# A change to a kernel

A Trainium2 kernel in raw Bass. Each change is traced through the code before it is run; then its result is given, and at the end why.

## The inputs

From the reference program:

~~~python
D_MODEL = 1024
BATCH = 1
SEQ = 512
DEPTH = 1
D_FF = 2816
ROPE_THETA = 10000.0
NORM_EPS = 1e-6
Q_BLOCK = 128
H_A = 8
Q_LORA = 384
KV_LORA = 256
D_NOPE = 64
D_ROPE_A = 32
D_V_A = 64
H_IDX = 8
D_IDX = 32
TOPK_MAX = 256
DIL_PAIRS = ((128, 1), (512, 4), (2048, 16))
N_GROUPS_B = 3
H_B = 4
D_HEAD_B = 64
N_MOD = 9
COLS = (Q_LORA, KV_LORA, D_ROPE_A, D_IDX, H_IDX, 3 * N_GROUPS_B * H_B * D_HEAD_B, 2 * D_MODEL)
D_IN = sum(COLS)
WIDTH_A = H_A * D_V_A
WIDTH_B = H_B * D_HEAD_B
D_MIX = D_MODEL
EPS = 1e-6
MLA_HEADS = 8
MLA_QK_NOPE = 64
MLA_QK_ROPE = 32
MLA_QK_DIM = MLA_QK_NOPE + MLA_QK_ROPE
MLA_V_DIM = 64
MLA_Q_RANK = 256
MLA_KV_RANK = 128
MLA_WIDTH = MLA_HEADS * MLA_V_DIM
ATTN_BLOCK = 128
RET_HEADS = 8
RET_HEAD_DIM = 64
RET_WIDTH = RET_HEADS * RET_HEAD_DIM
RET_CHUNK = 128
IN_SPLITS = (
    MLA_Q_RANK,
    MLA_KV_RANK,
    MLA_QK_ROPE,
    RET_WIDTH, RET_WIDTH, RET_WIDTH, RET_WIDTH,
)
IN_COLS = sum(IN_SPLITS)
PEER_HEADS = 8
PEER_N_KEYS = 128
def setup_inputs(seed=0):
    out = dict(first_inputs(seed))
    for name, value in second_inputs(seed + 1).items():
        if name != "x":
            out[name + "_2"] = value
    return out
def setup_inputs(seed=0):
    import zlib
    import numpy as np
    out = dict(_drawn_inputs(seed))
    spreads = {}
    factors = {'g_pre_ffn2': 2.712,
     'g_post_ffn2': 3.287,
     'g_q_norm_2': 8.0,
     'g_kv_norm_2': 5.061,
     'g_ret_norm_2': 18.271,
     'g_final_2': 7.821,
     'g_norm2_2': 5.245}
    for name, (base, spread) in spreads.items():
        noise = np.random.default_rng([zlib.crc32(name.encode()), seed]).standard_normal(out[name].shape)
        drawn = base * np.exp(spread * noise) if base else spread * noise
        out[name] = __import__('jax').numpy.asarray(drawn.astype(out[name].dtype))
    for name, factor in factors.items():
        out[name] = (out[name] * factor).astype(out[name].dtype)
    return out
~~~

## The kernel

This version passes the check below. Parts that the changes do not touch are left out, as marked.

~~~python
from contextlib import ExitStack
import numpy as np
import concourse.bass as bass
from concourse import mybir
F32 = mybir.dt.float32
F32R = mybir.dt.float32r
I32 = mybir.dt.int32
U32 = mybir.dt.uint32
ALU = mybir.AluOpType
ACT = mybir.ActivationFunctionType
AX = mybir.AxisListType
P = 128
S = 512
D = 1024
TT = S // P
# ... lines 16 to 22 left out
QL, KVL, NOPE, ROPE_A, DV = 384, 256, 64, 32, 64
HEADS = 8
IDX = 32
# ... lines 26 to 34 left out
DQ = NOPE + ROPE_A
# ... lines 36 to 57 left out
        at = sum(x.shape[1] for x in parts)
# ... lines 59 to 95 left out
        self.eng, self.sem, self.n = eng, sem, 0
# ... lines 97 to 102 left out
    nc.scalar.activation(stat, stat, ACT.Sqrt, scale=1.0 / n, bias=b.const("eps")).then_inc(rooted, 1)
class Bufs:
    def __init__(self, nc):
        self.nc, self.sems = nc, []
    def sem(self, name):
        self.sems.append(self.nc.alloc_semaphore(name))
        return self.sems[-1]
    def split_pair(self, own, name, chunks):
        return [own.enter_context(self.nc.sbuf_tensor(f"{name}_{part}", [P, chunks, S], F32R)) for part in ("hi", "lo")]
# ... lines 112 to 115 left out
def mm(nc, out, lhsT, rhs, start, stop):
    return nc.tensor.matmul(out, lhsT, rhs, start=start, stop=stop, skip_group_check=True)
def warm_up(nc, b, n):
    for _ in range(n):
        mm(nc, b.ps[:, 7, :], b.const("identity"), b.const("decay_mask"), True, True)
# ... lines 121 to 128 left out
        self.before, self.dmas_before = 0, 0
# ... lines 130 to 138 left out
        for at, k, src in srcs:
            w = src.shape[-1]
            sp.dma_start(self.raw[:, j, at:at + k * w].rearrange("p (k n) -> p k n", k=k), src).then_inc(self.arrived[j], 16)
    def round(self, act, n, j, dmas, width=SLOT, first=False):
# ... lines 143 to 146 left out
    def rest(self, dve, n, j, width=SLOT):
# ... lines 148 to 173 left out
            def _(sp):
                sp.dma_start(pos_i[0:TT, :], d["positions"].rearrange("a (i p) -> (a i) p", p=P)).then_inc(pos_in, 16)
                sp.dma_start(pos_i[TT:2 * TT, :],
                             d["positions_2"].rearrange("a (i p) -> (a i) p", p=P)).then_inc(pos_in, 16)
                sp.dma_start(b.consts[:, :], d["const_pack"][:, 0:CONSTS["keys"][0]]).then_inc(const_in, 16)
                prefetch(sp, range(0, 1))
                sp.wait_ge(vec_in, 16 * n_vec_dma)
                prefetch(sp, range(1, EARLY_SLOTS))
# ... lines 182 to 200 left out
            def _(pe):
                pe.wait_ge(const_in, 16)
                pe.wait_ge(pos_float, 1)
                ident = b.const("identity")
                nc.tensor.transpose(b.ps[:, 0, 0:2 * TT], pos_rows[:, :], ident[0:2 * TT, 0:2 * TT]).then_inc(cols_up, 1)
                pe.wait_ge(vec_in, 16 * n_vec_dma)
                nc.tensor.transpose(b.ps[:, 1, 0:NVEC], vec_rows[:, :], ident[0:NVEC, 0:NVEC]).then_inc(cols_up, 1)
                nc.tensor.transpose(b.ps[:, 2, 0:NMOD], bias_rows[:, :], ident[0:NMOD, 0:NMOD]).then_inc(cols_up, 1)
# ... lines 209 to 239 left out
MOD_W = 512
# ... lines 241 to 244 left out
def add_chunk(nc, b, dve, w, acc, c_at, part, before, terms=DC):
# ... lines 246 to 255 left out
        ins = mm(nc, ps[:, bass.ds(col + q, 1)], acc[:, q * P:(q + 1) * P], b.const("ones")[:, 0:1], True, True)
# ... lines 257 to 263 left out
    src, at = (d["w_mod"], n) if n < EARLY_1 else (d["w_ada_2"], n - EARLY_1)
# ... lines 265 to 270 left out
    N = EARLY_1 + EARLY_2
    with ExitStack() as own:
        acc = own.enter_context(nc.sbuf_tensor("mod_acc", [P, 2, MOD_W], F32))
        part = b.sem("mod_part")
# ... lines 275 to 279 left out
            def _(sp):
                sp.dma_start(b.x[:, :, :], d["x"].rearrange("a (i p) n -> p (a i) n", p=P)).then_inc(x_in, 16)
                for n in range(NSLOT, N):
                    sp.wait_ge(summed, n - NSLOT + 1)
                    load_early(sp, d, w, w_in, n)
                sp.wait_ge(x_in, 16)
# ... lines 286 to 301 left out
            def _(pe):
                for n in range(N):
                    pe.wait_ge(w_in[n % NSLOT], 16 * (n // NSLOT + 1))
                    for q in range(MOD_COLS):
                        for k in range(ON_DVE, DC):
                            c = (0 if n < EARLY_1 else DC) + k
                            mm(nc, b.ps[:, 1, n * MOD_COLS + q:n * MOD_COLS + q + 1],
                               w[:, n % NSLOT, k, q * P:(q + 1) * P], b.silu_c[:, c:c + 1], k == ON_DVE, k == DC - 1)
                    pe.wait_ge(part, (n + 1) * ON_DVE)
                    sum_columns(nc, b, acc[:, n % 2, :], b.ps[:, 0, :], n * MOD_COLS).then_inc(summed, 1)
# ... lines 312 to 315 left out
        flat = b.rows[:, :, :].rearrange("p a n -> p (a n)").rearrange("p (k n) -> p k n", n=MOD_W)
# ... lines 317 to 319 left out
        self.part = b.sem("late_part")
        self.summed = b.sem("late_summed")
        self.out = b.sem("late_out")
    def load(self, sp, block, c, j, at, first=False):
# ... lines 324 to 327 left out
    def add(self, dve, block, c, j, pair, first=False):
# ... lines 329 to 339 left out
        for block, lo, hi, at in ((0, 0, LATE_1, EARLY_1 * MOD_COLS),
                                  (1, LATE_1, LATE_1 + LATE_2, NMOD1 + EARLY_2 * MOD_COLS)):
# ... lines 342 to 347 left out
    N = LATE_1 + LATE_2
# ... lines 349 to 380 left out
            def _(pe):
                for c in (N - 2, N - 1):
                    late.sums(pe, c, c % 2)
                for n in range(12):
                    pe.wait_ge(diag_ready, n + 1)
                    if n >= 2:
                        pe.wait_ge(row_out, n - 1)
                    mm(nc, b.ps[:, 1 + n % 2, :], b.const("ones"), diag[:, n % 2, :, :].rearrange("p a c -> p (a c)"),
                       True, True).then_inc(row_up, 1)
            @block.scalar
            def _(act):
                for n in range(12):
                    act.wait_ge(row_up, n + 1)
                    nc.scalar.activation(b.rows[:, n // 2, (n % 2) * 512:(n % 2) * 512 + 512], b.ps[:, 1 + n % 2, :],
                                         ACT.Copy).then_inc(row_out, 1)
# ... lines 396 to 418 left out
            def _(sp):
                for n in range(2):
                    load(sp, n)
# ... lines 422 to 511 left out
        def _(sp):
            for m in range(2):
                job_slot(ws, sp, next_jobs, m)
        @block.scalar
        def _(act):
            for src, hi, _lo in chunks:
                nc.scalar.activation(hi, src, ACT.Copy).then_inc(hi_done, 1)
            for m in range(2):
                job_round(ws, act, next_jobs, m)
        @block.vector
        def _(dve):
            for n, (src, hi, lo) in enumerate(chunks):
                dve.wait_ge(hi_done, n + 1)
                nc.vector.tensor_tensor(lo, src, hi, ALU.subtract)
            for m in range(2):
                job_rest(ws, dve, next_jobs, m)
def gate_up_slot(ws, sp, n, j, wg, wu, at, first=False):
    cols = bass.ds(at, P)
    ws.load(sp, n, j, [(0, DC, wg[:, :, cols]), (DC * P, DC, wu[:, :, cols])], first)
def stage_swiglu(nc, b, tag, wg, wu, w_down, h_hi, h_lo, ws, late=None):
# ... lines 532 to 562 left out
                    def beside(at, j, first=False):
                        if late:
                            late.load(sp, part, at + c0, j, (at + (EARLY_2 if part else EARLY_1)) * MOD_W, first)
# ... lines 566 to 704 left out
        ws = WeightStream(nc, b, own, tag, own.enter_context(nc.sbuf_tensor(f"{tag}_w_raw", [P, 2, SLOT], F32)))
        wg = w_gate.rearrange("a (k p) n -> p (a k) n", p=P)
        wu = w_up.rearrange("a (k p) n -> p (a k) n", p=P)
        ws.first = [(32, SLOT)] * 2
# ... lines 709 to 714 left out
class ProjectWeights:
# ... lines 716 to 722 left out
    def load(self, sp, n):
        src, nk = self.sources[n]
        sp.dma_start(self.w[:, n % 2, 0:nk, 0:src.shape[-1]],
                     src.rearrange("(k p) n -> p k n", p=P)).then_inc(self.w_in[n % 2], 16)
def stage_project(nc, b, tag, jobs, weights, ropes=(), copies=(), beside=None):
    slots, w, w_in = 2, weights.w, weights.w_in
    with ExitStack() as own:
        tmp = own.enter_context(nc.sbuf_tensor(f"{tag}_tmp", [P, 4, 256], F32))
        multiplied = b.sem(f"{tag}_multiplied")
        def rope(dve, q):
            n, x1, x2, cos, sin, _d = ropes[q]
# ... lines 734 to 750 left out
        with nc.Block() as block:
            @block.sync
            def _(sp):
                for n in range(slots, len(jobs)):
                    sp.wait_ge(up, (n - slots + 1) * TT)
                    weights.load(sp, n)
            @block.tensor
            def _(pe):
                for n, (src, nk, lhsT, _s) in enumerate(jobs):
                    width = src.shape[-1]
# ... lines 761 to 770 left out
            def _(act):
                for n, (src, _n, _l, stores) in enumerate(jobs):
                    for i in acts:
                        act.wait_ge(up, n * TT + i + 1)
                        for dst, ps in stores(i, b.ps[:, (n % 2) * TT + i, 0:src.shape[-1]]):
                            ins = nc.scalar.activation(dst, ps, ACT.Copy)
                        ins.then_inc(out_act, 1)
# ... lines 778 to 796 left out
                def _(pool):
                    for dst, src in copies:
                        nc.gpsimd.tensor_copy(dst, src)
def job_slot(ws, sp, jobs, m):
    HALF = DC // 2
    src = jobs[m // 2][0].rearrange("(k p) n -> p k n", p=P)
# ... lines 803 to 811 left out
        ws = WeightStream(nc, b, inner, tag, inner.enter_context(nc.sbuf_tensor(f"{tag}_w_raw", [P, 2, SLOT], F32)))
        jobs = jobs_of(h)
        ws.first = [(16, DC // 2 * jobs[0][0].shape[-1])] * 2
        stage_norm_turn(nc, b, f"{tag}_nt", scale_at, shift_at, *h, prefetch=(ws, lambda sp, n: job_slot(ws, sp, jobs, n)),
                        post_row=post_row)
        stage_project_split(nc, b, tag, jobs, ws, ropes=ropes, norms=norms, norms_after=norms_after)
def stage_project_split(nc, b, tag, jobs, ws, add_row=None, ropes=(), norms=(), norms_after=0):
    HALF = DC // 2
    with ExitStack() as own:
# ... lines 821 to 824 left out
        stat = own.enter_context(nc.sbuf_tensor(f"{tag}_stat", [P, max(1, len(norms)), TT], F32))
# ... lines 826 to 829 left out
        inverted = b.sem(f"{tag}_inverted")
        n_slots = 2 * len(jobs)
        width = [job[0].shape[-1] for job in jobs]
# ... lines 833 to 837 left out
        def rope(dve, q):
# ... lines 839 to 851 left out
            nc.vector.tensor_tensor(x2, tmp(2), tmp(3), ALU.add).then_inc(rotated, 1)
# ... lines 853 to 855 left out
        def norm_roots(act):
            act.wait_ge(out_act, 2 * (norms_after + 1))
            act.wait_ge(out_dve, 2 * (norms_after + 1))
            for n, (t, w) in enumerate(norms):
                for i in range(TT):
                    if n:
                        act.wait_ge(squares, (n - 1) * TT + i + 1)
                    nc.scalar.activation(b.tok[:, i, 512:512 + w], t(i), ACT.Square,
                                         accum_out=stat[:, n, i:i + 1]).then_inc(squares, 1)
            for n, (t, w) in enumerate(norms):
                root_mean(nc, b, act, stat[:, n, :], w, squares, TT * len(norms), rooted)
        def norm_scale(dve):
            for n, (t, w) in enumerate(norms):
                dve.wait_ge(rooted, n + 1)
                nc.vector.reciprocal(stat[:, n, :], stat[:, n, :]).then_inc(inverted, 1)
                dve.wait_ge(inverted, n + 1)
# ... lines 872 to 887 left out
            def _(sp):
                for m in range(first, n_slots):
                    job_slot(ws, sp, jobs, m)
            @block.scalar
            def _(act):
                for m in range(n_slots + 2):
                    if first <= m < n_slots:
                        job_round(ws, act, jobs, m)
                    if m >= 2 and m % 2 == 0 and add_row is None:
                        evacuate(act, m // 2 - 1, (0, 2), lambda dst, ps: nc.scalar.activation(dst, ps, ACT.Copy), out_act)
                    if norms and m == 2 * norms_after + 3:
                        norm_roots(act)
# ... lines 900 to 919 left out
                def _(pool):
                    for n in range(len(jobs)):
                        at = slice(n * 512, (n + 1) * 512)
                        for i in range(TT):
                            pool.wait_ge(out_dve, n * TT + i + 1)
                            nc.gpsimd.tensor_tensor(b.x[:, i, at], b.x[:, i, at], b.tok[:, i, at], ALU.add)
# ... lines 926 to 942 left out
def stage_turn(nc, b, tag, jobs, prefetch=None):
# ... lines 944 to 947 left out
    with nc.Block() as block:
        if prefetch:
            @block.sync
            def _(sp):
                prefetch(sp)
        @block.tensor
        def _(pe):
            ident = b.const("identity")
            for n, (src, f, _d, _s) in enumerate(jobs):
                if n >= NB:
                    pe.wait_ge(out_act if n % 2 == 0 else out_dve, (n - NB) // 2 + 1)
                for i in range(TT):
                    ins = nc.tensor.transpose(b.ps[0:f, n % NB, i * P:(i + 1) * P], src(i), ident)
                ins.then_inc(turned, 1)
        @block.scalar
        def _(act):
            for n, (_src, f, dst, scale) in enumerate(jobs):
                if n % 2 == 0:
                    act.wait_ge(turned, n + 1)
                    nc.scalar.activation(dst, b.ps[0:f, n % NB, :], ACT.Copy,
                                         scale=1.0 if scale is None else scale).then_inc(out_act, 1)
        @block.vector
        def _(dve):
            for n, (_src, f, dst, scale) in enumerate(jobs):
                if n % 2:
                    dve.wait_ge(turned, n + 1)
                    if scale is None:
                        ins = nc.vector.tensor_copy(dst, b.ps[0:f, n % NB, :])
# ... lines 976 to 1083 stand in the diff
    with ExitStack() as own:
        neg = own.enter_context(nc.sbuf_tensor(f"{tag}_neg", [P, 2, width], F32))
        prob = own.enter_context(nc.sbuf_tensor(f"{tag}_prob", [P, 4, width], F32))
        prob_t = own.enter_context(nc.sbuf_tensor(f"{tag}_prob_t", [P, 4, width], F32))
        neg_max = own.enter_context(nc.sbuf_tensor(f"{tag}_neg_max", [P, N], F32))
        total = own.enter_context(nc.sbuf_tensor(f"{tag}_total", [P, N], F32))
        inverse = own.enter_context(nc.sbuf_tensor(f"{tag}_inverse", [P, N], F32))
        scores_up = b.sem(f"{tag}_pair_scores_up")
        biased = b.sem(f"{tag}_biased")
        exp_done = b.sem(f"{tag}_exp_done")
        inverted = b.sem(f"{tag}_inverted")
        scaled = b.sem(f"{tag}_scaled")
        prob_up = b.sem(f"{tag}_prob_turned")
        prob_out = b.sem(f"{tag}_prob_t_out")
        values_up = b.sem(f"{tag}_pair_values_up")
        value_out = b.sem(f"{tag}_value_out")
        flat = b.ps[:, :, :].rearrange("p k n -> p (k n)")
        size = [bias.shape[-1] for _p, bias, _v, _d in items]
        def turn_ps(n):
            return flat[:, 2048:2048 + size[n]]
        def score_ps(n):
            return flat[:, (n % 2) * 1024:(n % 2) * 1024 + size[n]]
        def value_ps(n):
            at = DV * (n % 2)
            return b.ps[at:at + DV, 6 + n % 2, 0:P]
        with nc.Block() as block:
            @block.tensor
            def _(pe):
                ident = b.const("identity")
                def scores(p):
                    if p >= 1:
                        pe.wait_ge(biased, 2 * p)
                    for one, two in zip(items[2 * p][0], items[2 * p + 1][0]):
                        for n, (col, cols, lhsT, rhs) in ((2 * p, one), (2 * p + 1, two)):
                            ins = mm(nc, score_ps(n)[:, col:col + cols], lhsT, rhs, True, True)
                    ins.then_inc(scores_up, 1)
                def turn(n):
                    pe.wait_ge(scaled, n + 1)
                    if n >= 1:
                        pe.wait_ge(prob_out, n)
                    for k in range(size[n] // P):
                        ins = nc.tensor.transpose(turn_ps(n)[:, k * P:(k + 1) * P], prob[:, n % 4, k * P:(k + 1) * P], ident)
                    ins.then_inc(prob_up, 1)
                def values(p):
                    pe.wait_ge(prob_out, 2 * p + 2)
                    if p >= 1:
                        pe.wait_ge(value_out, 2 * p)
                    for k in range(size[2 * p] // P):
                        for n in (2 * p, 2 * p + 1):
                            ins = mm(nc, value_ps(n), items[n][2][k], prob_t[:, n % 4, k * P:(k + 1) * P], k == 0,
                                     k == size[n] // P - 1)
                    ins.then_inc(values_up, 1)
                for p in range(NP + 2):
                    if p < NP:
                        scores(p)
                    if 0 <= p - 1 < NP:
                        turn(2 * p - 2)
                    if p >= 2:
                        values(p - 2)
                    if 0 <= p - 1 < NP:
                        turn(2 * p - 1)
            @block.vector
            def _(dve):
                if bias_in:
                    dve.wait_ge(bias_in, 16)
                for p in range(NP + 1):
                    for n in (2 * p, 2 * p + 1):
                        if p < NP:
                            dve.wait_ge(scores_up, p + 1)
                            if n >= 2:
                                dve.wait_ge(exp_done, n - 1)
                            nc.vector.tensor_tensor_reduce(neg[:, n % 2, 0:size[n]], score_ps(n), items[n][1], -scale, 3e38,
                                                           ALU.add, ALU.min, neg_max[:, n:n + 1]).then_inc(biased, 1)
                    if p >= 1:
                        n = 2 * p - 2
                        dve.wait_ge(prob_up, n + 1)
                        if p >= 3:
                            dve.wait_ge(values_up, p - 2)
                        nc.vector.tensor_copy(prob_t[:, n % 4, 0:size[n]], turn_ps(n)).then_inc(prob_out, 1)
                    for n in (2 * p, 2 * p + 1):
                        if p < NP:
                            dve.wait_ge(exp_done, n + 1)
                            nc.vector.reciprocal(inverse[:, n:n + 1], total[:, n:n + 1]).then_inc(inverted, 1)
                            dve.wait_ge(inverted, n + 1)
# ... lines 1168 to 1172 left out
            def _(act):
                for p in range(NP + 2):
                    for n in (2 * p, 2 * p + 1):
                        if p < NP:
                            act.wait_ge(biased, n + 1)
                            if n >= 4:
                                act.wait_ge(prob_up, n - 3)
                            nc.scalar.activation(prob[:, n % 4, 0:size[n]], neg[:, n % 2, 0:size[n]], ACT.Exp, bias=neg_max[:, n:n + 1],
                                                 scale=-1.0, accum_out=total[:, n:n + 1]).then_inc(exp_done, 1)
                    if 0 <= p - 1 < NP:
                        n = 2 * p - 1
                        act.wait_ge(prob_up, n + 1)
                        if p >= 3:
                            act.wait_ge(values_up, p - 2)
                        nc.scalar.activation(prob_t[:, n % 4, 0:size[n]], turn_ps(n), ACT.Copy).then_inc(prob_out, 1)
                    if p >= 2:
                        for n in (2 * p - 4, 2 * p - 3):
                            act.wait_ge(values_up, p - 1)
                            nc.scalar.activation(items[n][3], value_ps(n), ACT.Copy).then_inc(value_out, 1)
def stage_index_scores(nc, b, q_idx_t, k_idx_t, w_idx, score):
    FILL = -1e37
    items = [(i, h) for i in range(1, TT) for h in range(HEADS)]
    with ExitStack() as own:
# ... lines 1196 to 1199 left out
        with nc.Block() as block:
            @block.tensor
            def _(pe):
                for n, (i, h) in enumerate(items):
                    if n >= 4:
                        pe.wait_ge(relu_done, n - 3)
                    at = 32 * (h % 4)
                    mm(nc, b.ps[:, n % 4, 0:(i + 1) * P], q_idx_t[at:at + 32, h // 4, i * P:(i + 1) * P],
                       k_idx_t[at:at + 32, 0:(i + 1) * P], True, True).then_inc(up, 1)
            @block.scalar
            def _(act):
                for n, (i, h) in enumerate(items):
                    act.wait_ge(up, n + 1)
                    if n >= 2:
                        act.wait_ge(added, n - 1)
                    nc.scalar.activation(relu[:, n % 2, 0:(i + 1) * P], b.ps[:, n % 4, 0:(i + 1) * P], ACT.Relu,
                                         scale=(IDX * HEADS) ** -0.5).then_inc(relu_done, 1)
            @block.vector
            def _(dve):
# ... lines 1219 to 1229 left out
                dve.wait_ge(added, len(items))
# ... lines 1231 to 1233 left out
class Selection:
    def __init__(self, nc, b, own, score):
        self.nc, self.score, self.done = nc, score, 0
        self.best = own.enter_context(nc.sbuf_tensor("idx_best", [P, 2, 8], F32))
        self.link = Chain(None, b.sem("select_chain"))
    def rounds(self, dve, count):
# ... lines 1240 to 1243 left out
        for _ in range(min(count, (TT - 1) * EACH - self.done)):
# ... lines 1245 to 1251 left out
def stage_gated_up(nc, b, d, parts, h, o_a, o_b, z, ws, next_jobs):
# ... lines 1253 to 1256 left out
    with ExitStack() as own:
# ... lines 1258 to 1261 left out
        part = b.tok[:, 2:4, :].rearrange("p j (g n) -> p j g n", g=2)
# ... lines 1263 to 1267 left out
        with nc.Block() as block:
# ... lines 1269 to 1302 left out
            def _(act):
                for src, hi, _lo in chunks:
                    nc.scalar.activation(hi, src, ACT.Copy).then_inc(split_hi, 1)
# ... lines 1306 to 1308 left out
                for m in range(DC):
# ... lines 1310 to 1321 left out
                    nc.scalar.activation(z[0][:, m, :], part[:, j, 0, :], ACT.Copy).then_inc(z_hi_done, 1)
                job_round(ws, act, next_jobs, 1)
            @block.vector
            def _(dve):
                for n, (src, hi, lo) in enumerate(chunks):
                    dve.wait_ge(split_hi, n + 1)
                    nc.vector.tensor_tensor(lo, src, hi, ALU.subtract).then_inc(split_lo, 1)
# ... lines 1329 to 1346 left out
            def _(pool):
                for m in range(DC):
                    z_m = part[:, m % 2, 0, :]
                    pool.wait_ge(read, 2 * (m + 1))
                    nc.gpsimd.tensor_tensor(z_m, z_m, part[:, m % 2, 1, :], ALU.add).then_inc(z_sum, 1)
                    pool.wait_ge(z_sum, m + 1)
                    pool.wait_ge(z_hi_done, m + 1)
                    nc.gpsimd.tensor_tensor(z[1][:, m, :], z_m, z[0][:, m, :], ALU.subtract).then_inc(z_done, 1)
# ... lines 1355 to 1364 left out
        score_up = b.sem("ret_score_up")
# ... lines 1366 to 1373 left out
        inverted = b.sem("ret_inverted")
# ... lines 1375 to 1378 left out
        def score_ps(j, half):
            return b.ps[:, 2 * (j % 2) + half, 0:S - j * P]
        with nc.Block() as block:
            @block.sync
            def _(sp):
                at = CONSTS["head_mean"][0]
                sp.dma_start(heads[:, :], const_pack[:, at:at + 2 * P]).then_inc(heads_in, 16)
            @block.tensor
            def _(pe):
                def scores(p, tiles):
                    for j in tiles:
                        for half in range(2):
                            n = p * 2 * TT + 2 * j + half
                            at = DH * half
                            if n >= 4:
                                pe.wait_ge(masked, n - 3)
                            mm(nc, score_ps(j, half), k_t[at:at + DH, p, j * P:(j + 1) * P], q_t[at:at + DH, p, j * P:S],
                               True, True).then_inc(score_up, 1)
                def values(p):
                    pe.wait_ge(masked, (p + 1) * 2 * TT)
                    if p >= 2:
                        pe.wait_ge(normed, p - 1)
                    for j in range(TT):
                        for half in range(2):
                            h, at = 2 * p + half, DH * half
                            ins = mm(nc, b.ps[at:at + DH, 4 + p % 2, j * P:S], v[:, j, h * DH:(h + 1) * DH],
                                     kept[:, p % 2, half, j, 0:S - j * P], j == 0, j == TT - 1)
                    ins.then_inc(y_up, 1)
# ... lines 1407 to 1493 left out
def stage_peer(nc, b, d, h, out):
# ... lines 1495 to 1533 left out
    feat = b.feat[:, :, :].rearrange("p a n -> p (a n)")
# ... lines 1535 to 1559 left out
    with ExitStack() as own:
        def sb(name, shape, dt=F32):
            return own.enter_context(nc.sbuf_tensor(name, shape, dt))
# ... lines 1563 to 1615 left out
        exp_done = b.sem("peer_exp_done")
# ... lines 1617 to 1649 left out
        with nc.Block() as block:
# ... lines 1651 to 1765 left out
            def _(dve):
# ... lines 1767 to 1943 left out
                for i in range(ND):
# ... lines 1945 to 1947 left out
                    nc.vector.tensor_tensor(b.x[:, i, :], b.x[:, i, :], b.tok[:, i, :], ALU.add).then_inc(added, 1)
# ... lines 1949 to 1952 left out
            def _(act):
                def u_round(n):
# ... lines 1955 to 1959 left out
                    nc.scalar.activation(u_hi[:, n % 2, :, :].rearrange("p k c -> p (k c)"),
                                         u_raw[:, n // 2 % 2, n % 2, :, :].rearrange("p k c -> p (k c)"),
                                         ACT.Copy).then_inc(u_hi_done, 1)
                def v_round(m):
# ... lines 1964 to 1966 left out
                    nc.scalar.activation(v_hi[:, m % 2, :], v_raw[m // 2 % 2][:, m % 2, :], ACT.Copy).then_inc(v_hi_done, 1)
                def w_round(m):
# ... lines 1969 to 1971 left out
                    nc.scalar.activation(w_hi[:, m % 2, :], slots[(KEPT + m) % NS], ACT.Copy).then_inc(w_hi_done, 1)
# ... lines 1973 to 1979 left out
                def q_cols(g):
# ... lines 1981 to 1983 left out
                    nc.scalar.activation(q_ring[:, g % 4, :], b.ps[:, 6 + g % 2, :], ACT.Copy).then_inc(q_out, 1)
                def score_cols(g):
                    act.wait_ge(s_up, g + 1)
                    nc.scalar.activation(s[:, :, g, :], b.ps[:, g % 2, :].rearrange("p (i k) -> p i k", i=TT),
                                         ACT.Copy).then_inc(s_out, 1)
                def list_cols(i):
                    act.wait_ge(list_up, i + 1)
                    nc.scalar.activation(lists_t[:, i, :, :].rearrange("p a t -> p (a t)"), b.ps[:, 4, 0:3 * P],
                                         ACT.Copy).then_inc(list_out, 1)
                def exps(i):
                    act.wait_ge(routed, whole_at[i])
                    nc.scalar.activation(lists[:, i % 2, 2, :], lists[:, i % 2, 2, :], ACT.Exp).then_inc(exp_done, 1)
                def gate_cols(n):
# ... lines 1997 to 2004 left out
                    nc.scalar.activation(dst, b.ps[:, gate_banks[n % 4], :].rearrange("p (t k) -> p t k", t=BATCH),
                                         ACT.Copy).then_inc(gate_out, 1)
                    if q == PER_CHUNK - 1:
# ... lines 2008 to 2012 left out
                        nc.scalar.activation(near, stage[c % 2][:, KEPT:KEPT + QUAD, :], ACT.Copy).then_inc(gate_near, 1)
                u_round(0)
                u_round(1)
                nc.scalar.activation(iota_ps, b.const("iota"), ACT.Copy).then_inc(keys_up, 1)
                act.wait_ge(sub_up, 1)
                nc.scalar.activation(sub_keys_t.rearrange("p g k -> p (g k)"), b.ps[:, 5, 0:2 * P],
                                     ACT.Copy).then_inc(sub_out, 1)
# ... lines 2020 to 2026 left out
                nc.scalar.activation(keys_ps, keys[:, :], ACT.Copy).then_inc(keys_up, 1)
# ... lines 2028 to 2050 left out
                def square(n, i):
                    act.wait_ge(added, n + 1)
                    nc.scalar.activation(feat[:, i * D:(i + 1) * D], b.x[:, i, :], ACT.Square,
                                         accum_out=b.stat[:, i:i + 1]).then_inc(squares, 1)
                    act.wait_ge(squares, n + 1)
                    nc.scalar.activation(b.stat[:, i:i + 1], b.stat[:, i:i + 1], ACT.Sqrt, scale=1.0 / D,
                                         bias=b.const("eps")).then_inc(rooted, 1)
# ... lines 2058 to 2075 left out
            def _(pe):
                ident = b.const("identity")
# ... lines 2078 to 2111 left out
                def sums_of(m):
# ... lines 2113 to 2115 left out
                    for i in range(ND):
                        tok = slice(i * P, (i + 1) * P)
# ... lines 2118 to 2175 left out
def cols3(t, i, c0, heads, width):
    return t[:, i, c0:c0 + heads * width].rearrange("p (h c) -> p h c", c=width)
def job_ropes(b, n, t, c0, heads, pos, decay=None, width=DH, at=0, half=DH // 2, table=ROPE_A // 2):
    out = []
    for i in range(TT):
        v = cols3(t, i, c0, heads, width)
        cos = b.cos[:, pos * TT + i, table:table + half].unsqueeze(1).to_broadcast([P, heads, half])
        sin = b.sin[:, pos * TT + i, table:table + half].unsqueeze(1).to_broadcast([P, heads, half])
        factors = decay and (v, b.const(decay)[:, i * HEADS:(i + 1) * HEADS].unsqueeze(2).to_broadcast([P, HEADS, DH]))
        out.append((n, v[:, :, at:at + half], v[:, :, at + half:at + 2 * half], cos, sin, factors))
    return out
def shared_ropes(b, n, t, c0, pos):
    half = ROPE_A // 2
    at = slice(pos * TT, (pos + 1) * TT)
    return [(n, t[:, :, c0:c0 + half], t[:, :, c0 + half:c0 + 2 * half], b.cos[:, at, 0:half], b.sin[:, at, 0:half], None)]
def mixer_one(nc, b, d):
# ... lines 2192 to 2200 stand in the diff
        with ExitStack() as dil:
            qk = dil.enter_context(nc.sbuf_tensor("dil_qk", [P, TT, 2 * HQ * DH], F32))
            v = dil.enter_context(nc.sbuf_tensor("dil_v", [P, TT, HQ * DH], F32))
            def jobs_of(h):
                def plain(k, i):
                    return h[0][:, k, i * P:(i + 1) * P], h[1][:, k, i * P:(i + 1) * P]
                def strided(k, r):
                    return h[0][:, k, r:S:TT], h[1][:, k, r:S:TT]
                jobs = []
                for n in range(3):
                    at = C_QKV + 512 * n
                    jobs.append((w_in[:, at:at + 512], plain,
                                 lambda i, ps, n=n: [(qk[:, i, 512 * n:512 * n + 512], ps)]))
                for at, w in ((0, 512), (512, C_QKV - 512)):
                    jobs.append((w_in[:, at:at + w], plain, lambda i, ps, at=at, w=w: [(lat[:, i, at:at + w], ps)]))
# ... lines 2216 to 2227 left out
            with ExitStack() as att:
                qk_t = att.enter_context(nc.sbuf_tensor("dil_qk_t", [P, HQ, S], F32))
                bias = att.enter_context(nc.sbuf_tensor("dil_bias", [P, TT, S + 2 * P], F32))
                bias_in = b.sem("dil_bias_in")
                with ExitStack() as index:
# ... lines 2233 to 2239 left out
                    def load_first(sp):
                        weights.load_first(sp)
                        sp.dma_start(bias[:, :, :], d["dilated_bias"].rearrange("p (r n) -> p r n", r=TT)).then_inc(bias_in, 16)
# ... lines 2243 to 2256 left out
                items = []
# ... lines 2258 to 2275 left out
        with ExitStack() as dsa:
            q_t = dsa.enter_context(nc.sbuf_tensor("dsa_q_t", [DQ, HEADS, S], F32))
            k_t = dsa.enter_context(nc.sbuf_tensor("dsa_k_t", [DQ, HEADS, S], F32))
            v = dsa.enter_context(nc.sbuf_tensor("dsa_v", [P, TT, HEADS * DV], F32))
            with ExitStack() as prep:
# ... lines 2281 to 2298 left out
                jobs.append((w_uk, 2, from_kv,
                             lambda i, ps: [(cols3(kk, i, 0, HEADS, DQ)[:, :, 0:NOPE],
                                             ps.rearrange("p (h c) -> p h c", c=NOPE))]))
                jobs.append((w_uv, 2, from_kv, lambda i, ps: [(v[:, i, :], ps)]))
                ropes = []
                for n in range(2):
                    ropes += job_ropes(b, n, q, 384 * n, 384 // DQ, 0, None, DQ, NOPE, ROPE_A // 2, 0)
                copies = [(cols3(kk, i, 0, HEADS, DQ)[:, :, NOPE:DQ],
                           lat[:, i, C_KR:C_KR + ROPE_A].unsqueeze(1).to_broadcast([P, HEADS, ROPE_A])) for i in range(TT)]
                stage_project(nc, b, "uq1", jobs, weights, ropes, copies, lambda dve, n: selection.rounds(dve, (4, 4, 5, 3, 0)[n + 1]))
                jobs = []
                for src, dst in ((q, q_t), (kk, k_t)):
# ... lines 2311 to 2319 stand in the diff
        ws.before, ws.dmas_before, ws.first = 2 * DC, 32 * DC, True
        jobs = output_jobs(b, d["w_o"].rearrange("a k n -> (a k) n"), z)
        with ExitStack() as gated:
# ... lines 2323 to 2351 stand in the diff
        y_t = b.tok[:, :, :].rearrange("p i (a n) -> p (i a) n", n=S)
        lat = mix.enter_context(nc.sbuf_tensor("latents2", [P, TT, C2_RET], F32))
        with ExitStack() as heads:
            rq = heads.enter_context(nc.sbuf_tensor("ret_q", [P, TT, RW], F32))
            rk = heads.enter_context(nc.sbuf_tensor("ret_k", [P, TT, RW], F32))
            rv = heads.enter_context(nc.sbuf_tensor("ret_v", [P, TT, RW], F32))
            rg = heads.enter_context(nc.sbuf_tensor("ret_g", [P, TT, RW], F32))
            def jobs_of(h):
                def plain(k, i):
                    return h[0][:, k, i * P:(i + 1) * P], h[1][:, k, i * P:(i + 1) * P]
                jobs = []
                for n, t in enumerate((rq, rk, rv, rg)):
                    at = C2_RET + n * RW
                    jobs.append((w_in[:, at:at + RW], plain, lambda i, ps, t=t: [(t[:, i, :], ps)]))
# ... lines 2366 to 2371 left out
            with ExitStack() as ret:
                q_t = ret.enter_context(nc.sbuf_tensor("ret_q_t", [P, 4, S], F32))
                k_t = ret.enter_context(nc.sbuf_tensor("ret_k_t", [P, 4, S], F32))
# ... lines 2375 to 2379 left out
        with ExitStack() as mla:
            q_t = mla.enter_context(nc.sbuf_tensor("mla_q_t", [DQ, HEADS, S], F32))
            k_t = mla.enter_context(nc.sbuf_tensor("mla_k_t", [DQ, HEADS, S], F32))
            v = mla.enter_context(nc.sbuf_tensor("mla_v", [P, TT, HEADS * DV], F32))
            with ExitStack() as prep:
# ... lines 2385 to 2410 left out
                for n in range(2):
                    ropes += job_ropes(b, n, q, 384 * n, 384 // DQ, 1, None, DQ, NOPE, ROPE_A // 2, 0)
                copies = [(cols3(kk, i, 0, HEADS, DQ)[:, :, NOPE:DQ],
                           lat[:, i, C2_KR:C2_KR + ROPE_A].unsqueeze(1).to_broadcast([P, HEADS, ROPE_A]))
# ... lines 2415 to 2417 left out
                for src, dst in ((q, q_t), (kk, k_t)):
                    jobs += [(lambda i, h=h, src=src: src[:, i, h * DQ:(h + 1) * DQ], DQ, dst[:, h, :], None)
                             for h in range(HEADS)]
                stage_turn(nc, b, "mlaqk", jobs)
            with ExitStack() as att:
                bias = att.enter_context(nc.sbuf_tensor("mla_bias", [P, S + P], F32))
                with nc.Block() as block:
                    @block.vector
# ... lines 2426 to 2432 stand in the diff
        jobs = output_jobs(b, d["w_out_2"].rearrange("a k n -> (a k) n"), y)
        stage_split(nc, b, "y_split", [(y_t, *y)], ws, jobs)
        stage_project_split(nc, b, "o2", jobs, ws, add_row=3)
def peer(nc, b, d, out):
    with ExitStack() as own:
        h = b.split_pair(own, "query_h", DC)
        stage_norm_turn(nc, b, "nt5", 4, 12, *h, keep_tokens=b.tok[:, TT - 1, :])
        stage_peer(nc, b, d, h, out)
def build_program(nc, d, out, upto=99):
    b = Bufs(nc)
    b.n_freq = ROPE_A // 2 + DH // 2
    with ExitStack() as ctx:
        def sb(name, shape, dt=F32):
            return ctx.enter_context(nc.sbuf_tensor(name, shape, dt))
        b.consts = sb("consts", [P, CONSTS["keys"][0]])
        b.x = sb("residual", [P, TT, D])
        b.tok = sb("tok", [P, TT, D])
        b.feat = sb("feat", [P, DC, S])
# ... lines 2451 to 2460 left out
        b.ps = ctx.enter_context(nc.psum_tensor("ps", [P, 8, 512], F32))
        def const(name):
            at, n = CONSTS[name]
            return b.consts[:, at:at + n]
        b.const = const
# ... lines 2466 to 2514 left out
~~~

## The check

Each version is built for the chip and then run in the instruction-level simulator with its race detector on. The run must end, and the outputs must be finite and agree with the reference within bounds. A version can fail by a data race, a semaphore race, a deadlock, NaN or inf, wrong values, a read of memory that it has not written, or a refusal by the build. The simulator fills memory that was never written with NaN and refuses most reads of bytes that still belong to an earlier tile.

## Change 1, to the kernel above

~~~diff
--- before.py
+++ after.py
@@ -976,108 +976,6 @@
                     else:
                         ins = nc.vector.tensor_scalar(dst, b.ps[0:f, n % NB, :], scale, None, ALU.mult)
                     ins.then_inc(out_dve, 1)
-def stage_attention(nc, b, tag, items, width, scale, beside=None):
-    N = len(items)
-    with ExitStack() as own:
-        neg = own.enter_context(nc.sbuf_tensor(f"{tag}_neg", [P, 2, width], F32))
-        prob = own.enter_context(nc.sbuf_tensor(f"{tag}_prob", [P, 2, width], F32))
-        prob_t = own.enter_context(nc.sbuf_tensor(f"{tag}_prob_t", [P, 2, width], F32))
-        neg_max = own.enter_context(nc.sbuf_tensor(f"{tag}_neg_max", [P, N], F32))
-        total = own.enter_context(nc.sbuf_tensor(f"{tag}_total", [P, N], F32))
-        inverse = own.enter_context(nc.sbuf_tensor(f"{tag}_inverse", [P, N], F32))
-        score_up = b.sem(f"{tag}_score_up")
-        biased = b.sem(f"{tag}_biased")
-        exp_done = b.sem(f"{tag}_exp_done")
-        prob_up = b.sem(f"{tag}_prob_turned")
-        prob_out = b.sem(f"{tag}_prob_t_out")
-        inverted = b.sem(f"{tag}_inverted")
-        value_up = b.sem(f"{tag}_value_up")
-        value_out = b.sem(f"{tag}_value_out")
-        flat = b.ps[:, :, :].rearrange("p k n -> p (k n)")
-        def score_ps(n):
-            return flat[:, (n % 2) * 1024:(n % 2) * 1024 + 1024]
-        turn_ps = flat[:, 2048:3072]
-        def value_ps(n):
-            return b.ps[:, 6 + n % 2, 0:DV]
-        with nc.Block() as block:
-            @block.tensor
-            def _(pe):
-                ident = b.const("identity")
-                def scores(n):
-                    if n >= 2:
-                        pe.wait_ge(biased, n - 1)
-                    for col, lhsT, rhs in items[n][0]:
-                        ins = mm(nc, score_ps(n)[:, col:col + rhs.shape[-1]], lhsT, rhs, True, True)
-                    ins.then_inc(score_up, 1)
-                def turn(n):
-                    pe.wait_ge(exp_done, n + 1)
-                    if n >= 1:
-                        pe.wait_ge(prob_out, n)
-                    for k in range(items[n][2] // P):
-                        ins = nc.tensor.transpose(turn_ps[:, k * P:(k + 1) * P], prob[:, n % 2, k * P:(k + 1) * P], ident)
-                    ins.then_inc(prob_up, 1)
-                def values(n):
-                    pe.wait_ge(prob_out, n + 1)
-                    if n >= 2:
-                        pe.wait_ge(value_out, n - 1)
-                    rhs = items[n][3]
-                    for k in range(len(rhs)):
-                        ins = mm(nc, value_ps(n), prob_t[:, n % 2, k * P:(k + 1) * P], rhs[k], k == 0, k == len(rhs) - 1)
-                    ins.then_inc(value_up, 1)
-                for n in range(N + 2):
-                    if n == 1 and not beside:
-                        warm_up(nc, b, 8)
-                    if n < N:
-                        scores(n)
-                    if 0 <= n - 1 < N:
-                        turn(n - 1)
-                    if 0 <= n - 2:
-                        values(n - 2)
-            @block.vector
-            def _(dve):
-                for n in range(N + 1):
-                    if n < N:
-                        _p, bias, w, _v, _d = items[n]
-                        dve.wait_ge(score_up, n + 1)
-                        if n >= 2:
-                            dve.wait_ge(exp_done, n - 1)
-                        nc.vector.tensor_tensor_reduce(neg[:, n % 2, 0:w], score_ps(n)[:, 0:w], bias, -scale, 3e38,
-                                                       ALU.add, ALU.min, neg_max[:, n:n + 1]).then_inc(biased, 1)
-                        if beside:
-                            beside(dve, n)
-                    if n >= 1:
-                        m = n - 1
-                        dve.wait_ge(exp_done, m + 1)
-                        nc.vector.reciprocal(inverse[:, m:m + 1], total[:, m:m + 1]).then_inc(inverted, 1)
-                        if m % 2 == 0:
-                            w = items[m][2]
-                            dve.wait_ge(prob_up, m + 1)
-                            if m >= 2:
-                                dve.wait_ge(value_up, m - 1)
-                            nc.vector.tensor_copy(prob_t[:, m % 2, 0:w], turn_ps[:, 0:w]).then_inc(prob_out, 1)
-            @block.scalar
-            def _(act):
-                for n in range(N + 2):
-                    if n < N:
-                        w = items[n][2]
-                        act.wait_ge(biased, n + 1)
-                        if n >= 2:
-                            act.wait_ge(prob_up, n - 1)
-                        nc.scalar.activation(prob[:, n % 2, 0:w], neg[:, n % 2, 0:w], ACT.Exp, bias=neg_max[:, n:n + 1],
-                                             scale=-1.0, accum_out=total[:, n:n + 1]).then_inc(exp_done, 1)
-                    m = n - 1
-                    if 0 <= m < N and m % 2 == 1:
-                        w = items[m][2]
-                        act.wait_ge(prob_up, m + 1)
-                        if m >= 2:
-                            act.wait_ge(value_up, m - 1)
-                        nc.scalar.activation(prob_t[:, m % 2, 0:w], turn_ps[:, 0:w], ACT.Copy).then_inc(prob_out, 1)
-                    m = n - 2
-                    if m >= 0:
-                        act.wait_ge(value_up, m + 1)
-                        act.wait_ge(inverted, m + 1)
-                        nc.scalar.activation(items[m][4], value_ps(m), ACT.Copy,
-                                             scale=inverse[:, m:m + 1]).then_inc(value_out, 1)
 def stage_attention_pairs(nc, b, tag, items, width, scale, bias_in=None, beside=None):
     N = len(items)
     NP = N // 2
@@ -2192,9 +2090,11 @@
     w_in = d["w_in"].rearrange("a k n -> (a k) n")
     HQ = GRP * HB
     with ExitStack() as mix:
+        words = b.tok[:, :, :].rearrange("p i n -> p (i n)")
+        at_of = (0, 3 * D, 3 * D + S)
+        last_at = (768, 896, 1408, 512)
         latents = mix.enter_context(ExitStack())
         lat = latents.enter_context(nc.sbuf_tensor("latents", [P, TT, C_QKV], F32))
-        oa_t = b.tok[:, 0:2, :].rearrange("p a (c n) -> p (a c) n", n=S)
         score = b.tok[:, 0:2, :].rearrange("p a (c n) -> p (a c) n", n=S)
         selection = Selection(nc, b, latents, score)
         ob_t = b.tok[:, 2, :].rearrange("p (c n) -> p c n", n=S)
@@ -2311,9 +2211,12 @@
                     jobs += [(lambda i, h=h, src=src: src[:, i, h * DQ:(h + 1) * DQ], DQ, dst[:, h, :], None)
                              for h in range(HEADS)]
                 stage_turn(nc, b, "dsaqk", jobs)
-            latent_attention(nc, b, "dsa", q_t, k_t, v,
-                             lambda i: score[:, i, 0:(i + 1) * P] if i else b.const("causal_bias"), oa_t,
-                             lambda dve, n: selection.rounds(dve, 1 if n % 4 < 3 else 0))
+            def oa(part, k, i):
+                at = at_of[k] + i * P if k < 3 else last_at[i]
+                return words[part:part + DV, at:at + P]
+            latent_pairs(nc, b, "dsa", q_t, k_t, v,
+                         lambda i: score[:, i, 0:(i + 1) * P] if i else b.const("causal_bias"), oa,
+                         lambda dve, p: selection.rounds(dve, 1))
         latents.close()
         z = b.split_pair(mix, "z", DC)
         ws = WeightStream(nc, b, mix, "gated", b.feat_slots)
@@ -2323,29 +2226,21 @@
             h = b.split_pair(gated, "gated_h", DC)
             o_a = b.split_pair(gated, "branch_a", 4)
             o_b = b.split_pair(gated, "branch_b", 2)
-            stage_gated_up(nc, b, d, [(b.feat, *h), (oa_t, *o_a), (ob_t, *o_b)], h, o_a, o_b, z, ws, jobs)
+            branch_a = [(src.rearrange("p (k n) -> p k n", n=n), o_a[0][:, k:k + kn, c:c + n], o_a[1][:, k:k + kn, c:c + n])
+                        for src, n, k, kn, c in ((words[:, 0:S], S, 0, 1, 0), (words[:, 3 * D:4 * D], S, 1, 2, 0),
+                                                 (words[:, 768:1024], 256, 3, 1, 0), (words[:, 1408:1536], P, 3, 1, 256),
+                                                 (words[:, 512:640], P, 3, 1, 384))]
+            stage_gated_up(nc, b, d, [(b.feat, *h), *branch_a, (ob_t, *o_b)], h, o_a, o_b, z, ws, jobs)
         stage_project_split(nc, b, "o1", jobs, ws)
-def latent_attention(nc, b, tag, q_t, k_t, v, bias, o_t, beside=None):
-    with ExitStack() as own:
-        o = own.enter_context(nc.sbuf_tensor(f"{tag}_o", [P, TT, HEADS * DV], F32))
-        items = []
-        for i in range(TT):
-            for h in range(HEADS):
-                w = (i + 1) * P
-                items.append(([(0, q_t[:, h, i * P:w], k_t[:, h, 0:w])], bias(i), w,
-                              [v[:, k, h * DV:(h + 1) * DV] for k in range(i + 1)], o[:, i, h * DV:(h + 1) * DV]))
-        stage_attention(nc, b, tag, items, S, DQ ** -0.5, beside)
-        stage_turn(nc, b, f"{tag}o", [(lambda i, n=n: o[:, i, n * P:(n + 1) * P], P, o_t[:, n, :], None)
-                                      for n in range(4)])
-def latent_pairs(nc, b, tag, q_t, k_t, v, bias, o_t):
+def latent_pairs(nc, b, tag, q_t, k_t, v, bias, o_t, beside=None):
     items = []
     for i in range(TT):
         for h in range(HEADS):
             w = (i + 1) * P
             at = DV * (h % 2)
             items.append(([(0, w, q_t[:, h, i * P:w], k_t[:, h, 0:w])], bias(i),
-                          [v[:, k, h * DV:(h + 1) * DV] for k in range(i + 1)], o_t[at:at + DV, h // 2, i * P:w]))
-    stage_attention_pairs(nc, b, tag, items, S, DQ ** -0.5)
+                          [v[:, k, h * DV:(h + 1) * DV] for k in range(i + 1)], o_t(at, h // 2, i)))
+    stage_attention_pairs(nc, b, tag, items, S, DQ ** -0.5, beside=beside)
 def mixer_two(nc, b, d):
     w_in = d["w_in_2"].rearrange("a k n -> (a k) n")
     with ExitStack() as mix:
@@ -2426,7 +2321,8 @@
                     def _(dve):
                         nc.vector.memset(bias[:, 0:S - P], 0.0)
                         nc.vector.tensor_copy(bias[:, S - P:S], b.const("causal_bias"))
-                latent_pairs(nc, b, "mla", q_t, k_t, v, lambda i: bias[:, S - (i + 1) * P:S], y_t[:, 0:4, :])
+                latent_pairs(nc, b, "mla", q_t, k_t, v, lambda i: bias[:, S - (i + 1) * P:S],
+                             lambda at, k, i: y_t[at:at + DV, k, i * P:(i + 1) * P])
         y = b.split_pair(mix, "y", DC)
         ws = WeightStream(nc, b, mix, "o2", b.feat_slots)
         ws.first = True
~~~

### Trace

1. The diff, in order.
 - It deletes `stage_attention`: its SBUF buffers, its semaphores, and its use of PSUM banks 0-3 (scores), 4-5 (turn) and 6-7 (values).
 - In `mixer_one` it adds `words` (flat `b.tok`, 4096 words), `at_of` and `last_at`, and drops `oa_t`.
 - The DSA call becomes `latent_pairs` with destination function `oa`. Its `beside` is now `selection.rounds(dve, 1)` per pair.
 - `stage_gated_up` gets five `branch_a` pieces in place of one `oa_t`.
 - `latent_attention` is deleted. `latent_pairs` takes a callable `o_t` and a `beside`.
 - The `mla` call passes a lambda for its destination.

2. Removed waits. Every wait in `stage_attention` guarded buffers that existed only in that function. The "dsao" `stage_turn` goes with it, and its input `o` goes too. The printed lines show no other caller. A use of `oa_t` inside 2216-2275 cannot be seen.

3. The pair machinery at DSA shapes. N = 32, NP = 16, width 512. `size[n]` is 128, 256, 384 or 512, and both members of a pair share i.
 - Scores go to `flat[:, 0:512]` and `flat[:, 1024:1536]` (banks 0 and 2), the turn to bank 4, values to banks 6 and 7.
 - p=0: `scores(0)` has no wait. DVE reduces n=0 and n=1, so `biased` reaches 2. ACT takes both exps, so `exp_done` reaches 2. DVE inverts and, in unseen lines, must raise `scaled`.
 - p=1: `scores(1)` waits `biased` 2, then `turn(0)` waits `scaled` 1. DVE copies, `prob_out` = 1, and `turn(1)` waits for that 1. ACT copies, `prob_out` = 2.
 - p=2: `turn(2)` waits `prob_out` 2, already met. `values(0)` waits 2, then ACT evacuates n=0 and 1.
 - p=17: `values(15)` waits `prob_out` 32 and `value_out` 30. The latter is met by pair 14's evacuation at ACT p=16. No cycle appears.

4. Operand legality. Value matmuls write `b.ps[at:at + DV, 6 + n % 2, 0:P]`, with at = 0 or 64. The Trainium skill's TensorE page ties the column tile to the output's start partition, at 0/32/64/96, so both positions are legal. The two interleaved groups use different banks, so the `has_written` clearing of one leaves the other alone. `oa` gives [64, 128] on the same start partition as its source.

5. Space. The old stage held 6 x 2 KiB plus `o` at 8 KiB = 20 KiB per partition. The new one holds (2+4+4) x 2 KiB = 20 KiB, with the same three [P, 32] statistics. There is no growth.

6. Do the new destinations overwrite live score rows? `score[:, i]` starts at word 512*i and is read for (i+1)*128 words: row 1 is 512-767, row 2 is 1024-1407, row 3 is 1536-2047.
 - k=0 lands in 0-511, row 0, for which `causal_bias` is used instead.
 - k=1 and k=2 land in 3072-4095, `tok[:, 3]`. `ob_t` is 2048-3071, so it is untouched.
 - k=3 lands at 768, 896 and 1408, in the unread tails, and at 512 for i=3.
 - That last one hits row 1, read by DVE for n=8..15. ACT writes it at p=17, after waiting `values_up` 16. That chain passes `prob_out`, `scaled` and `biased` of items long after n=15, so the reuse is ordered.

7. Could a selection round touch the tails? Its printed header hides the width. The first k=3 write is pair 3's evacuation at ACT p=5. Row 1 has to be selected before the p=4 reduce, so even a full-width round would be finished with row 1. The same reasoning covers 1408, written for pair 11 after row 2 was consumed.

8. Reassembly in `branch_a`. `words[:, 0:512]` goes to k=0. 3072-4095 split into n=512 goes to k=1 and 2, matching `at_of`. 768-1023 goes to k=3 columns 0-255, 1408-1535 to 256-383, and 512-639 to 384-511, matching `last_at`. Each piece's rearranged shape equals its destination slice: [P,1,512], [P,2,512], [P,1,256], [P,1,128], [P,1,128].

9. More chunks in `stage_gated_up`. ACT and DVE both iterate `chunks`, so `split_hi` counts follow the list. Does PE's wait on `split_lo` follow it too? Those lines (1269-1302) are left out, and no fault is printed.

10. `part = b.tok[:, 2:4, :]` now overlays k=1 and k=2 in `tok[:, 3]`, as it already overlays `ob_t` in `tok[:, 2]`. ACT copies every `chunks` entry before its m loop. DVE finishes all its `lo` subtractions in its loop before its later work. An m=0 product of branch a needs the whole of `o_a` split, which precedes m=1, the first use of j=1. The hazard closes as far as the PE waits, unseen, cover the chunks.

11. Round count of the selection. `(TT - 1) * EACH` rounds are due in total. Row 3 must be finished before the reduces of n=24 (p=12). The old schedule gave 3 rounds per 4 items, 18 before n=24. The new one gives one per pair if `beside` is called once per p: 12 before p=12, 8 before p=8 and 4 before p=4.
 - `uq1` contributes up to 4+4+5+3 = 16. The rounds given during the dilated attention, and `EACH`, are in left-out lines.
 - Rows start at i=1 and row 0 needs no selection, which suggests 128 kept keys. Eight per round would then be 16 rounds per row, 48 in all. On that estimate 48 - 12 = 36 must precede, 20 of them from the dilated stage.
 - Whether that stage supplies them is not printed. A shortfall would leave row 3 partly selected and give finite wrong values.

12. The `mla` lambda yields `y_t[at:at+DV, k, i*P:(i+1)*P]`. The old slice was `i * P:w` with w = (i+1)*P, so it is identical.

13. Weighing. Address layout, ordering, shapes and space all close. The riskiest new access is the i=3 write over row 1, closed by `act.wait_ge(values_up, p - 1)` and its chain. The remaining exposure is the smaller number of selection rounds, which could give wrong values, but no printed line establishes a shortfall. A pass is the more likely outcome.

Verdict before the run: it passes the check (chance of passing: 66 in 100).

### Result

The version passed the check. It also gave the right result on a Trainium2 chip.

## Why change 1 passed

A near version failed with a data race:

~~~text
RaceCondition: Single-core race (core 0)
READ(tok) without proper synchronization with prior op WRITE(tok) which is Activation instruction #305, but this READ is only synchronized with Activation instructions through #303.
Prior Instruction I-5916 : ACT Activation wait:S[dsa_pair_values_up]>=2 out=[dt.float32@tok_set+512:[[4096, 64], [1, 128]]] in=[dt.float32@ps_set+3072:[[4096, 64], [1, 128]], 0, 1, 0] func=ActivationFunctionType.Copy  update:S[dsa_value_out]++1
[cut]
~~~

From that version to this one (the hunks that bear on the fault; 2 others are left out):

~~~diff
--- before.py
+++ after.py
@@ -2091,7 +2091,9 @@
     HQ = GRP * HB
     with ExitStack() as mix:
+        words = b.tok[:, :, :].rearrange("p i n -> p (i n)")
+        at_of = (0, 3 * D, 3 * D + S)
+        last_at = (768, 896, 1408, 512)
         latents = mix.enter_context(ExitStack())
         lat = latents.enter_context(nc.sbuf_tensor("latents", [P, TT, C_QKV], F32))
-        oa_t = b.tok[:, 0:2, :].rearrange("p a (c n) -> p (a c) n", n=S)
         score = b.tok[:, 0:2, :].rearrange("p a (c n) -> p (a c) n", n=S)
         selection = Selection(nc, b, latents, score)
@@ -2210,6 +2212,9 @@
                              for h in range(HEADS)]
                 stage_turn(nc, b, "dsaqk", jobs)
+            def oa(part, k, i):
+                at = at_of[k] + i * P if k < 3 else last_at[i]
+                return words[part:part + DV, at:at + P]
             latent_pairs(nc, b, "dsa", q_t, k_t, v,
-                         lambda i: score[:, i, 0:(i + 1) * P] if i else b.const("causal_bias"), oa_t,
+                         lambda i: score[:, i, 0:(i + 1) * P] if i else b.const("causal_bias"), oa,
                          lambda dve, p: selection.rounds(dve, 1))
         latents.close()
@@ -2231,5 +2240,5 @@
             at = DV * (h % 2)
             items.append(([(0, w, q_t[:, h, i * P:w], k_t[:, h, 0:w])], bias(i),
-                          [v[:, k, h * DV:(h + 1) * DV] for k in range(i + 1)], o_t[at:at + DV, h // 2, i * P:w]))
+                          [v[:, k, h * DV:(h + 1) * DV] for k in range(i + 1)], o_t(at, h // 2, i)))
     stage_attention_pairs(nc, b, tag, items, S, DQ ** -0.5, beside=beside)
 def mixer_two(nc, b, d):
~~~

The risk is where the branch output lands while `score` is still being read. `score` is `b.tok[:, 0:2]`: row 1 at words 512-767, row 2 at 1024-1407, row 3 at 1536-2047. The pair stage evacuates each pair while later rows still wait, whereas the deleted "dsao" call of `stage_turn` filled `oa_t` only after the attention.

The near version kept `oa_t` over those same words. Its message names an ACT copy to `tok_set+512`, waiting `dsa_pair_values_up` >= 2: pair 1 (n=2, i=0, k=1), at ACT trip p=3, on top of row 1. The reader is not named. Likely it is the DVE reduce of n=8. DVE has by then waited `exp_done` 8, and on ACT the order is exp 6, exp 7, the copy of n=5, evacuation of n=2, which fits "through #303" against #305.

Now `at_of = (0, 3 * D, 3 * D + S)` puts k=0 in unused row 0 and k=1, 2 at 3072-4095. `last_at = (768, 896, 1408, 512)` puts k=3 in unread tails, and over row 1 only for pair 15, behind `act.wait_ge(values_up, p - 1)` with value 16. That comes through the probabilities of items after n=15. The rule, from the message and the code: within one `nc.Block()`, a write needs a wait ordering it against other engines' reads of the same words.

The trace in hindsight. Step 6 decided it: each output slot against the live score rows, and the 512 write behind `values_up` 16. Step 2 is false: "guarded buffers that existed only in that function"; `pe.wait_ge(biased, n - 1)` and `pe.wait_ge(value_out, n - 1)` guard areas of the shared `b.ps`. It also passes over what the removed call of `stage_turn` did: it delayed the write of `oa_t` until all score reads were over. Steps 7, 9, 10 and 11 rested on left-out lines. Step 11's 128 kept keys, 48 rounds and 20 from the dilated stage are a guess; the pass shows no shortfall large enough to fail the check, and no race at the split waits of steps 9 and 10.

To carry over. When a stage starts storing results during its loop instead of after it, map every result slot onto the words that later trips still read, and for each overlap find the wait that orders the store after the last reader.
